# A change to a kernel

A Trainium2 kernel in Tile. Each change is traced through the code before it is run; then its result is given, and at the end why.

## The inputs

From the reference program:

~~~python
D_MODEL = 1024
BATCH = 1
SEQ = 512
DEPTH = 1
GRID_W = 64
CTX_LEN = 256
N_ADA = 6
HG_HEADS = 8
HG_DK = 128
HG_DV = 128
HG_CHUNK = 64
CONV_CH = 1024
CONV_K = 31
ATT_HEADS = 8
ATT_KV_HEADS = 4
ATT_GROUP = ATT_HEADS // ATT_KV_HEADS
HEAD_DIM = 128
ROPE_THETA = 10000.0
Q_BLOCK = 128
PEER_HEADS = 8
PEER_NKEYS = 128
PEER_EXPERTS = PEER_NKEYS * PEER_NKEYS
PEER_DQ = 256
PEER_TOPK = 16
PEER_BLOCK = 128
N_BRANCH = 3
EPS = 1e-6
ALPHA = (2 * DEPTH) ** 0.25
BETA = (8 * DEPTH) ** -0.25
IN_SPLITS = (
    ('hg_q', HG_HEADS * HG_DK),
    ('hg_f_fwd', HG_HEADS * HG_DK),
    ('hg_f_bwd', HG_HEADS * HG_DK),
    ('hg_i', HG_HEADS * HG_DV),
    ('hg_g', HG_HEADS * HG_DV),
    ('conv_glu', 2 * CONV_CH),
    ('att_q', ATT_HEADS * HEAD_DIM),
    ('att_k', ATT_KV_HEADS * HEAD_DIM),
    ('att_v', ATT_KV_HEADS * HEAD_DIM),
    ('merge_gate', N_BRANCH * D_MODEL),
)
IN_WIDTH = sum(w for _, w in IN_SPLITS)
_first_inputs = setup_inputs
~~~

The reference program's inputs, by name, type and shape:

~~~text
x: float32 [1, 512, 1024]
c: float32 [1, 1024]
ctx: float32 [1, 256, 1024]
c_ctx: float32 [1024]
w_ada: float32 [1, 1024, 6144]
b_ada: float32 [1, 6144]
w_in: float32 [1, 1024, 12288]
hg_lb_logits: float32 [1, 2, 1024]
hg_norm_g: float32 [1, 128]
w_hg_o: float32 [1, 1024, 1024]
conv_dw: float32 [1, 31, 1024]
conv_b: float32 [1, 1024]
conv_ln_g: float32 [1, 1024]
conv_ln_b: float32 [1, 1024]
w_conv_o: float32 [1, 1024, 1024]
att_qn_g: float32 [1, 128]
att_kn_g: float32 [1, 128]
w_att_o: float32 [1, 1024, 1024]
w_out: float32 [1, 1024, 1024]
ln1_g: float32 [1, 1024]
ln1_b: float32 [1, 1024]
peer_wq: float32 [1, 1024, 2048]
peer_k1: float32 [1, 128, 128]
peer_k2: float32 [1, 128, 128]
peer_u: float32 [1, 16384, 1024]
peer_v: float32 [1, 16384, 1024]
ln2_g: float32 [1, 1024]
ln2_b: float32 [1, 1024]
~~~

## The kernel

This version passes the check below. Parts that the changes do not touch are left out, as marked.

~~~python
from contextlib import ExitStack
import numpy as np
import concourse.bass as bass
import concourse.tile as tile
from concourse import mybir
from concourse.masks import make_identity
F32 = mybir.dt.float32
F32R = mybir.dt.float32r
I32 = mybir.dt.int32
U32 = mybir.dt.uint32
U8 = mybir.dt.uint8
BF16 = mybir.dt.bfloat16
F16 = mybir.dt.float16
GS = 2.0 ** 15
AF = mybir.ActivationFunctionType
ALU = mybir.AluOpType
AX = mybir.AxisListType
PSUM = bass.MemoryType.PSUM
T, TC, D, KT = 512, 256, 1024, 8
NB, NBC = T // 128, TC // 128
H = 8
NCAND = 50
TOPK = 16
EPS = 1e-6
ALPHA = 2 ** 0.25
TINY = float(np.finfo(np.float32).tiny)
LEVELS = (1, 2, 4, 8, 16, 32, 64)
Z_Q, Z_FF, Z_FB, Z_I, Z_G, Z_CA, Z_CG, Z_AQ, Z_AK, Z_AV, Z_MG = 0, 8, 16, 24, 32, 40, 48, 56, 64, 68, 72
# ... lines 29 to 31 left out
    def cols(w, n):
        w = w.reshape(KT, 128, w.shape[-1] // n, n)
        return np.ascontiguousarray(w.transpose(2, 1, 0, 3))
    def part(v):
        return np.ascontiguousarray(v.reshape(-1, 128).T)
# ... lines 37 to 78 left out
def body(tc, I, O):
    nc = tc.nc
    V, A, P, G = nc.vector, nc.scalar, nc.tensor, nc.gpsimd
    def dbg(name, src):
        if name in O:
            nc.sync.dma_start(O[name], src)
    def ap3(t, off, *dims):
        a = t[:]
        return bass.AP(tensor=a.tensor, offset=a.offset + off, ap=[list(a.ap[0])] + [list(d) for d in dims])
    def rowbc(src, n):
        return bass.AP(tensor=src.tensor, offset=src.offset, ap=[[0, 128], [1, n]])
    es = ExitStack()
    const = es.enter_context(tc.tile_pool(name="const", bufs=1))
    wes = ExitStack()
    wp = es.enter_context(tc.tile_pool(name="w", bufs=8))
    pms_ = ExitStack()
    pmm = pms_.enter_context(tc.tile_pool(name="pmm", bufs=3, space=PSUM))
    ident = const.tile([128, 128], F32, name="ident")
    make_identity(nc, ident)
    ones = const.tile([128, 1], F32, name="ones")
    V.memset(ones, 1.0)
    mhalf = const.tile([128, 8], F32, name="mhalf")
    V.memset(mhalf, -0.5)
    def wload(src, subs=(V, V), raw=None):
        raw = wp.tile([128, KT, 128], F32, name="wraw", bufs=3) if raw is None else raw
        nc.sync.dma_start(raw, src)
        his, los = [], []
        for i in range(2):
            r = raw[:, 4 * i:4 * i + 4, :]
            hi = wp.tile([128, 4, 128], F32R, name="whi")
            A.activation(hi, r, AF.Copy)
            lo = wp.tile([128, 4, 128], F32R, name="wlo")
            subs[i].tensor_sub(lo, r, hi.bitcast(F32))
            his.append(hi)
            los.append(lo)
        return his, los
    def split(hi, lo, src):
        A.activation(hi, src, AF.Copy)
        V.tensor_sub(lo, src, hi.bitcast(F32))
    def mm3(out, l, r, first, last):
        (lh, ll), (rh, rl) = l, r
        P.matmul(out, ll, rh, start=first, stop=False)
        P.matmul(out, lh, rl, start=False, stop=False)
        P.matmul(out, lh, rh, start=False, stop=last)
    def projT(out, w, x):
        for k in range(KT):
            mm3(out, [a[k // 4][:, k % 4, :] for a in w], [a[:, k, :] for a in x], k == 0, k == KT - 1)
    def pspow(out, ps, mul, tmp):
        V.tensor_scalar(tmp, ps, mul, EPS, op0=ALU.mult, op1=ALU.add)
        G.tensor_tensor(out, tmp, mhalf[:, :tmp.shape[-1]], op=ALU.pow)
    mod = const.tile([128, 48, 2], F32, name="mod")
    silc = const.tile([128, KT, 2], F32, name="silc")
    bada = const.tile([128, 48], F32, name="bada")
    cc = const.tile([128, KT, 2], F32, name="cc")
    nc.scalar.dma_start(cc, I['cc'])
    nc.scalar.dma_start(bada, I['b_ada'])
    A.activation(silc, cc, AF.Sigmoid)
    V.tensor_mul(silc, silc, cc)
    silp = const.tile([128, KT, 4], F32R, name="silp")
    V.tensor_copy(silp[:, :, 0:2], silc)
    V.tensor_sub(silp[:, :, 2:4], silc, silp[:, :, 0:2].bitcast(F32))
    comb = const.tile([128, 2], F32, name="comb")
    V.tensor_add(comb[:4, :], ident[:4, 0:2], ident[:4, 2:4])
    def ada_src(t, q_):
        return I['w_ada'][t, :, q_ * 2:q_ * 2 + 2, :].rearrange("p k (a e) -> p (k a) e", e=128)
    def ada(t, pool, row, rbufs, weights):
        ps = pmm.tile([128, 512], F32, name="mm")
        for q_ in range(4):
            his, los = weights(q_)
            for i in range(2):
                k = q_ * 2 + i
                hi, lo = [x[i].rearrange("p k e -> p (k e)") for x in (his, los)]
                P.matmul(ps[:4, :], silp[:, k, :], hi, start=k == 0, stop=False)
                P.matmul(ps[:2, :], silp[:, k, 0:2], lo, start=False, stop=k == KT - 1)
            if q_ < 3:
                yield
        row = pool.tile([128, 512], F32, name=row, bufs=rbufs)
        V.tensor_copy(row[:4, :], ps[:4, :])
        yield
        pt = pmm.tile([128, 4, 2], F32, name="mm")
        for i in range(4):
            P.matmul(pt[:, i, :], row[:4, i * 128:(i + 1) * 128], comb[:4, :], start=True, stop=True)
        V.tensor_tensor(mod[:, 4 * t:4 * t + 4, :], pt, bada[:, 4 * t:4 * t + 4, None].to_broadcast([128, 4, 2]), op=ALU.add)
        yield
    es1 = ExitStack()
    es2 = ExitStack()
    xp = es2.enter_context(tc.tile_pool(name="xp", bufs=1))
    xhl = [xp.tile([128, KT, T], F32R, name=n) for n in ("xh", "xl")]
    cxs = ExitStack()
    cx = cxs.enter_context(tc.tile_pool(name="cx", bufs=1))
    chl = [cx.tile([128, KT, TC], F32R, name=n) for n in ("ch", "cl")]
    css = ExitStack()
    cst = css.enter_context(tc.tile_pool(name="cst", bufs=1))
    masks = cst.tile([128, 7, 128], U8, name="masks")
    hgn = cst.tile([128, 1], F32, name="hgn")
    nc.scalar.dma_start(hgn, I['hg_g'])
    dw = cst.tile([128, KT, 31], F32, name="dw")
    nc.scalar.dma_start(dw, I['dw'])
    chan = {}
    for n in ('cb', 'clg', 'clb'):
        chan[n] = cst.tile([128, KT], F32, name=n)
        nc.scalar.dma_start(chan[n], I[n])
    hcs = ExitStack()
    hc = hcs.enter_context(tc.tile_pool(name="hc", bufs=1))
    og = hc.tile([128, H, T], F32, name="og")
    u = hc.tile([128, KT, T], F32, name="u")
    hs = ExitStack()
    hp = hs.enter_context(tc.tile_pool(name="hp", bufs=2))
    psc = hs.enter_context(tc.tile_pool(name="psc", bufs=2, space=PSUM))
    pms = hs.enter_context(tc.tile_pool(name="pms", bufs=3, space=PSUM))
    for half in range(2):
        ks = range(4 * half, 4 * half + 4)
        for t in (half, 2 + half):
            for _ in ada(t, hp, "sg", 2, lambda q_: wload(ada_src(t, q_), (V, V), hp.tile([128, KT, 128], F32, name=("F", "KS", "QP")[q_ % 3]))):
                pass
        V.tensor_scalar(mod[:, 8 + ks[0]:12 + ks[0], :], mod[:, 8 + ks[0]:12 + ks[0], :], 1.0, None, op0=ALU.add)
        for src, hl, j, n in (('xT', xhl, 0, T), ('cT', chl, 1, TC)):
            for k in ks:
                raw = hp.tile([128, T], F32, name="sg")
                nc.scalar.dma_start(raw[:, :n], I[src][:, k, :])
                xm = hp.tile([128, T], F32, name="KM")
                V.tensor_scalar(xm[:, :n], raw[:, :n], mod[:, 8 + k, j:j + 1], mod[:, k, j:j + 1], op0=ALU.mult, op1=ALU.add)
                split(hl[0][:, k, :], hl[1][:, k, :], xm[:, :n])
    mf = hp.tile([128, 7, 128], F32, name="F")
    nc.scalar.dma_start(mf, I['masks'])
    V.tensor_copy(masks, mf)
    lbl = cst.tile([128, 2, H], F32, name="lbl")
    nc.scalar.dma_start(lbl, I['lbl'])
    lbe = cst.tile([128, 2, H], F32, name="lbe")
    V.tensor_sub(lbe, lbl, lbl)
    A.activation(lbe, lbe, AF.Exp)
    lbp = cst.tile([128, 2, H], F32, name="lbp")
    V.reciprocal(lbp, lbe)
    V.tensor_mul(lbp, lbp, lbe)
    lb = cst.tile([128, 2, H], F32, name="lb")
    V.tensor_sub(lb, lbp, lbp)
    omlb = cst.tile([128, 2, H], F32, name="omlb")
    V.tensor_scalar(omlb, lb, -1.0, 1.0, op0=ALU.mult, op1=ALU.add)
    def gates(ps, h, d, f, k, n):
        s = hp.tile([128, T], F32, name="sg")
        A.activation(s[:, :n], ps, AF.Sigmoid)
        V.tensor_scalar(f, s[:, :n], omlb[:, d, h:h + 1], lb[:, d, h:h + 1], op0=ALU.mult, op1=ALU.add)
        V.tensor_scalar(f, f, TINY, None, op0=ALU.max)
        s = hp.tile([128, T], F32, name="sg")
        A.activation(s[:, :n], ps, AF.Sigmoid, scale=-1.0)
        V.tensor_scalar(k, s[:, :n], omlb[:, d, h:h + 1], None, op0=ALU.mult)
    def head(h, Vx, Vc):
        wq, wf, wb, wg = [wload(I['w_in'][z + h]) for z in (Z_Q, Z_FF, Z_FB, Z_G)]
        F = hp.tile([128, 2, T], F32, name="F")
        KS = hp.tile([128, 2, T], F32, name="KS")
        QP = hp.tile([128, 2, T], F32, name="QP")
        KT_ = hp.tile([128, 6, 128], F32, name="KTt")
        S = hp.tile([128, 2, NB, 128], F32, name="S")
        for d, w in ((0, wf), (1, wb)):
            ps = pmm.tile([128, T], F32, name="mm")
            projT(ps[:, :TC], w, chl)
            fc = hp.tile([128, TC], F32, name="fc")
            kc = hp.tile([128, TC], F32, name="kc")
            gates(ps[:, :TC], h, d, fc, kc, TC)
            sc = hp.tile([128, TC + 1], F32, name="scan")
            if d == 0:
                V.memset(sc[:, TC:TC + 1], 1.0)
                V.tensor_tensor_scan(ap3(sc, TC - 1, [-1, TC]), ap3(fc, TC - 1, [-1, TC]), ap3(fc, TC - 1, [-1, TC]),
                                     initial=1.0, op0=ALU.mult, op1=ALU.bypass)
                V.tensor_mul(kc, kc, sc[:, 1:])
            else:
                V.memset(sc[:, 0:1], 1.0)
                V.tensor_tensor_scan(sc[:, 1:], fc, fc, initial=1.0, op0=ALU.mult, op1=ALU.bypass)
                V.tensor_mul(kc, kc, sc[:, :TC])
            pt = pms.tile([128, NBC, 128], F32, name="ms")
            for b in range(NBC):
                P.transpose(pt[:, b, :], kc[:, b * 128:(b + 1) * 128], ident)
            kt = hp.tile([128, NBC, 128], F32, name="kct")
            A.activation(kt, pt, AF.Copy)
            ps = pms.tile([128, 128], F32, name="ms")
            for b in range(NBC):
                P.matmul(ps, kt[:, b, :], Vc[:, b, :], start=b == 0, stop=b == NBC - 1)
            V.tensor_copy(S[:, d, 0 if d == 0 else NB - 1, :], ps)
        for d, w in ((0, wf), (1, wb)):
            ps = pmm.tile([128, T], F32, name="mm")
            projT(ps, w, xhl)
            gates(ps, h, d, F[:, d, :], KS[:, d, :], T)
        ps = pmm.tile([128, T], F32, name="mm")
        projT(ps, wq, xhl)
        s = hp.tile([128, T], F32, name="sg")
        A.activation(s, ps, AF.Sigmoid)
        q = hp.tile([128, T], F32, name="q", bufs=1)
        V.tensor_mul(q, ps, s)
        for d in range(2):
            V.tensor_mul(QP[:, d, :], q, F[:, d, :])
        scT = hp.tile([128, NB, 128], F32, name="scT")
        KM = hp.tile([128, T], F32, name="KM")
        V.tensor_add(KM, KS[:, 0, :], KS[:, 1, :])
        ps = psc.tile([128, NB, 128], F32, name="sc")
# ... lines 273 to 276 left out
        for li, w_ in enumerate(LEVELS):
            n = T // w_
            KM = hp.tile([128, T], F32, name="KM")
            km4 = KM[:].rearrange("p (b x i) -> p b x i", x=2, i=w_)
            A.activation(km4, ap3(KS, 0, [2 * w_, n // 2], [T + w_, 2], [1, w_]), AF.Copy)
            ps = psc.tile([128, NB, 128], F32, name="sc")
# ... lines 283 to 290 left out
            nt = hp.tile([128, 2, n // 2], F32, name=f"tot{w_}", bufs=1)
            V.tensor_tensor(nt, ap3(tot, 0, [n, 2], [2, n // 2]), ap3(tot, 1, [n, 2], [2, n // 2]), op=ALU.mult)
            tot = nt
        for d in range(2):
            pt = pms.tile([128, 3, 128], F32, name="ms")
# ... lines 296 to 299 left out
        for d in range(2):
            for j in range(3):
                b = j if d == 0 else 3 - j
                nb = b + 1 if d == 0 else b - 1
                ps = pms.tile([128, 128], F32, name="ms")
                P.matmul(ps, KT_[:, 3 * d + b - d, :], Vx[:, b, :], start=True, stop=True)
                V.scalar_tensor_tensor(S[:, d, nb, :], S[:, d, b, :], tot[:, d, b:b + 1], ps, op0=ALU.mult, op1=ALU.add)
        oT = pms.tile([128, NB, 128], F32, name="ms")
# ... lines 308 to 312 left out
    def head_out(h, oT, wg):
        sq = hp.tile([128, T], F32, name="sg")
        A.activation(sq, oT, AF.Square)
        st = pms.tile([128, NB], F32, name="ms")
        for b in range(NB):
            P.matmul(st[:, b:b + 1], sq[:, b * 128:(b + 1) * 128], ones, start=True, stop=True)
        t1 = hp.tile([128, NB], F32, name="st1")
        rs = hp.tile([128, NB], F32, name="st2")
        pspow(rs, st, 1.0 / 128, t1)
        ps = pmm.tile([128, T], F32, name="mm")
        projT(ps, wg, xhl)
        s = hp.tile([128, T], F32, name="sg")
        A.activation(s, ps, AF.Sigmoid)
        V.scalar_tensor_tensor(s, ps, hgn, s, op0=ALU.mult, op1=ALU.mult)
        V.tensor_mul(s, oT, s)
        bc = pms.tile([128, NB, 128], F32, name="ms")
# ... lines 329 to 331 left out
    def conv(j):
        wg, wa = [wload(I['w_in'][z + j]) for z in (Z_CG, Z_CA)]
        ps = pmm.tile([128, T], F32, name="mm")
        projT(ps, wg, xhl)
        s = hp.tile([128, T], F32, name="sg")
        A.activation(s, ps, AF.Sigmoid)
        up = hp.tile([128, T + 30], F32, name="up")
        V.memset(up[:, :15], 0.0)
        V.memset(up[:, T + 15:], 0.0)
        ps = pmm.tile([128, T], F32, name="mm")
        projT(ps, wa, xhl)
        V.tensor_mul(up[:, 15:15 + T], ps, s)
        acc = u[:, j, :]
# ... lines 345 to 347 left out
    for h in range(H):
        w = wload(I['w_in'][Z_I + h])
        Vt = []
        for x, n in ((xhl, NB), (chl, NBC)):
            ps = pmm.tile([128, T], F32, name="mm")
            projT(ps[:, :n * 128], w, x)
            iT = hp.tile([128, T], F32, name="sg")
            A.activation(iT[:, :n * 128], ps[:, :n * 128], AF.Copy)
            pt = pms.tile([128, n, 128], F32, name="ms")
            for b in range(n):
                P.transpose(pt[:, b, :], iT[:, b * 128:(b + 1) * 128], ident)
            v = hp.tile([128, n, 128], F32, name=f"V{n}")
            A.activation(v, pt, AF.Copy)
            Vt.append(v)
        st = head(h, *Vt)
        conv(h)
        head_out(h, *st)
    hs.close()
    dbg('og', og)
    dbg('u', u)
    mx = ExitStack()
    mixp = mx.enter_context(tc.tile_pool(name="mixp", bufs=1, side="right"))
    mix = mixp.tile([128, KT, T], F32, name="mix")
    def merge(i, ohl, wname, pool, tmp="ms"):
        for j in range(KT):
            w = wload(I['w_in'][Z_MG + 8 * i + j])
            ps = pmm.tile([128, T], F32, name="mm")
            projT(ps, w, xhl)
            s = pool.tile([128, T], F32, name=tmp, bufs=2)
            A.activation(s, ps, AF.Sigmoid)
            w = wload(I[wname][j])
            ps = pmm.tile([128, T], F32, name="mm")
            projT(ps, w, ohl)
            if i == 0:
                V.tensor_mul(mix[:, j, :], ps, s)
            else:
                V.tensor_mul(s, ps, s)
                G.tensor_add(mix[:, j, :], mix[:, j, :], s)
    ms = ExitStack()
    mp = ms.enter_context(tc.tile_pool(name="mp", bufs=1))
    pst = ms.enter_context(tc.tile_pool(name="pst", bufs=2, space=PSUM))
    ohl = [mp.tile([128, KT, T], F32R, name=n) for n in ("ohi", "olo")]
    for j in range(KT):
        split(ohl[0][:, j, :], ohl[1][:, j, :], og[:, j, :])
    merge(0, ohl, 'w_hg_o', mp)
    def chan_mean(src, scale):
        st = pst.tile([128, NB], F32, name="st")
        for b in range(NB):
            for j in range(KT):
                P.matmul(st[:, b:b + 1], src[:, j, b * 128:(b + 1) * 128], ones, start=j == 0, stop=j == KT - 1)
        return st
    def bcast(cols):
        bc = pst.tile([128, NB, 128], F32, name="bc")
        for b in range(NB):
            P.matmul(bc[:, b, :], cols[:, b:b + 1].to_broadcast([128, 128]), ident, start=True, stop=True)
        return bc
    st = chan_mean(u, None)
    mu = mp.tile([128, NB], F32, name="mu")
    V.tensor_scalar(mu, st, 1.0 / D, None, op0=ALU.mult)
    bc = bcast(mu)
    sq = mp.tile([128, KT, T], F32, name="sq")
# ... lines 409 to 412 left out
    t1 = mp.tile([128, NB], F32, name="lt")
    rs = mp.tile([128, NB], F32, name="lrs")
    pspow(rs, st, 1.0 / D, t1)
    bc = bcast(rs)
    ohl = [mp.tile([128, KT, T], F32R, name=n) for n in ("ohi", "olo")]
    for j in range(KT):
# ... lines 419 to 421 left out
        s = mp.tile([128, T], F32, name="ms", bufs=2)
        A.activation(s, uj, AF.Sigmoid)
        V.tensor_mul(uj, uj, s)
        split(ohl[0][:, j, :], ohl[1][:, j, :], uj)
    merge(1, ohl, 'w_conv_o', mp)
    ms.close()
    hcs.close()
    css.close()
    pms_.close()
    oats = ExitStack()
    oat = oats.enter_context(tc.tile_pool(name="oat", bufs=1)).tile([128, H, T], F32, name="oat")
    ats = ExitStack()
    pmm = ats.enter_context(tc.tile_pool(name="pmm", bufs=2, space=PSUM))
    ap_ = ats.enter_context(tc.tile_pool(name="ap", bufs=2))
    pss = ats.enter_context(tc.tile_pool(name="pss", bufs=2, space=PSUM))
    ppt = ats.enter_context(tc.tile_pool(name="ppt", bufs=2, space=PSUM))
    cosT = ap_.tile([128, T], F32, name="cosT", bufs=1)
    sinT = ap_.tile([128, T], F32, name="sinT", bufs=1)
    swap = ap_.tile([128, 128], F32, name="swap", bufs=1)
    qng = ap_.tile([128, 2], F32, name="qng", bufs=1)
    for t_, n in ((cosT, 'cosT'), (sinT, 'sinT'), (swap, 'swap')):
        nc.scalar.dma_start(t_, I[n])
    nc.scalar.dma_start(qng[:, 0:1], I['att_qn_g'].rearrange("o d -> d o"))
    nc.scalar.dma_start(qng[:, 1:2], I['att_kn_g'].rearrange("o d -> d o"))
    identr = ap_.tile([128, 128], F32R, name="identr", bufs=1)
    V.tensor_copy(identr, ident)
    SC = 128 ** -0.5
    def square(ps, n):
        sq = ap_.tile([128, T], F32, name="asq", bufs=3)
        A.activation(sq[:, :n * 128], ps[:, :n * 128], AF.Square)
        return sq
    def stat(sq, n):
        st = pmm.tile([128, NB], F32, name="mm")
        for b in range(n):
            P.matmul(st[:, b:b + 1], sq[:, b * 128:(b + 1) * 128], ones, start=True, stop=True)
        t1 = ap_.tile([128, NB], F32, name="at", bufs=2)
        rs = ap_.tile([128, NB], F32, name="ars", bufs=5)
        pspow(rs[:, :n], st[:, :n], 1.0 / 128, t1[:, :n])
        return rs
    def rope(out, zg):
        rot = pmm.tile([128, T], F32, name="mm")
        P.matmul(rot, swap, zg, start=True, stop=True)
        r = ap_.tile([128, T], F32, name="asq", bufs=3)
        V.tensor_mul(r, rot, sinT)
        V.tensor_mul(out, zg, cosT)
        V.tensor_add(out, out, r)
    def bcast1(cols, n):
        bc = pmm.tile([128, NB, 128], F32, name="mm")
        for b in range(n):
            P.matmul(bc[:, b, :], cols[:, b:b + 1].to_broadcast([128, 128]), ident, start=True, stop=True)
        return bc[:].rearrange("p b t -> p (b t)")
    NS = NB + NBC
    ET = mybir.EngineType
    manual = {ET.PE, ET.DVE, ET.Activation, ET.Pool}
    order = ExitStack()
    order.enter_context(tc.manual_schedule(engines=manual))
    todo, ready = [], []
    ADA = {0: [4], 1: [5], 2: [6], 3: [7, 8, 9, 10, 11]}
    def want(z, *more):
        todo.extend([(I['w_in'][z], (G, G)) if isinstance(z, int) else (ada_src(z[0], q_), (G, G)) for z in (z,) + more
                     for q_ in range(1 if isinstance(z, int) else 4)])
    want(Z_AK, Z_AQ, Z_AV, Z_AQ + 1)
    for g in range(3):
        want((ADA[g][0],), Z_AK + g + 1, Z_AQ + 2 * g + 2, Z_AV + g + 1, Z_AQ + 2 * g + 3)
    want(*[(t,) for t in ADA[3]])
    def fetch_next(n=3):
        if todo and len(ready) < n:
            ready.append(wload(*todo.pop(0)))
    def feed():
        fetch_next(1)
        return ready.pop(0)
    kTs, Vas = {}, {}
    qT = [ap_.tile([128, T], F32R, name=n, bufs=1) for n in ("qh", "ql")]
    PT = [ap_.tile([128, NS, T], F32R, name=n, bufs=1) for n in ("PTh", "PTl")]
    SEG = ((xhl, NB, 0), (chl, NBC, NB))
    def key(g):
        kT = kTs[g] = [ap_.tile([128, T + TC], F32R, name=n) for n in ("kh", "kl")]
        w = feed()
        zs = []
        for x, n, o_ in SEG:
            ps = pmm.tile([128, T], F32, name="mm")
            for k in range(KT):
                mm3(ps[:, :n * 128], [a[k // 4][:, k % 4, :] for a in w], [a[:, k, :] for a in x], k == 0, k == KT - 1)
                if k == 3 and n == NB:
                    yield
            zg = ap_.tile([128, T], F32, name="zg", bufs=3)
            A.activation(zg[:, :n * 128], ps[:, :n * 128], AF.Copy, scale=qng[:, 1:2])
            zs.append((zg, square(ps, n)))
            yield
        rss = [stat(sq, n) for (x, n, o_), (zg, sq) in zip(SEG, zs)]
        yield
        for (x, n, o_), (zg, sq), rs in zip(SEG, zs, rss):
            k_ = ap_.tile([128, T], F32, name="qT", bufs=2)[:, :n * 128]
            if n == NB:
                rope(k_, zg)
                V.tensor_mul(k_, k_, bcast1(rs, n))
            else:
                V.tensor_mul(k_, zg[:, :n * 128], bcast1(rs, n)[:, :n * 128])
            sl = slice(o_ * 128, (o_ + n) * 128)
            split(kT[0][:, sl], kT[1][:, sl], k_)
            yield
    def value(g):
        Va = Vas[g] = [ap_.tile([128, NS, 128], F32R, name=n) for n in ("vh", "vl")]
        w = feed()
        vs = []
        for x, n, o_ in SEG:
            ps = pmm.tile([128, T], F32, name="mm")
            for k in range(KT):
                mm3(ps[:, :n * 128], [a[k // 4][:, k % 4, :] for a in w], [a[:, k, :] for a in x], k == 0, k == KT - 1)
                if k == 3 and n == NB:
                    yield
            vT = ap_.tile([128, T], F32, name="zg", bufs=3)
            A.activation(vT[:, :n * 128], ps[:, :n * 128], AF.Copy)
            vs.append(vT)
            yield
        for (x, n, o_), vT in zip(SEG, vs):
            pt = pmm.tile([128, NB, 128], F32, name="mm")
            for b in range(n):
                P.transpose(pt[:, b, :], vT[:, b * 128:(b + 1) * 128], ident)
            split(Va[0][:, o_:o_ + n, :], Va[1][:, o_:o_ + n, :], pt[:, :n, :])
            yield
    qs = {}
    def query(h):
        w = feed()
        ps = pmm.tile([128, T], F32, name="mm")
        for k in range(KT):
            mm3(ps, [a[k // 4][:, k % 4, :] for a in w], [a[:, k, :] for a in xhl], k == 0, k == KT - 1)
            if k % 2 and k < KT - 1:
                yield
        zg = ap_.tile([128, T], F32, name="zg", bufs=3)
        A.activation(zg, ps, AF.Copy, scale=qng[:, 0:1])
        sq = square(ps, NB)
        yield
        rs = stat(sq, NB)
        V.tensor_scalar(rs, rs, SC, None, op0=ALU.mult)
        yield
        qt = ap_.tile([128, T], F32, name="qT", bufs=2)
        rope(qt, zg)
        qs[h] = rs, qt
        yield
    def begin(h):
        split(qT[0], qT[1], qs[h][1])
    pb, sb = {}, {}
    def scores(h, b):
        S = sb[b] = pss.tile([128, T + TC], F32, name="S")
        for sl in (slice(0, T), slice(T, T + TC)):
            mm3(S[:, sl], [t_[:, b * 128:(b + 1) * 128] for t_ in qT], [t_[:, sl] for t_ in kTs[h // 2]], True, True)
    def softmax(h, b):
        rs = qs[h][0]
        S = sb.pop(b)
        m = ap_.tile([128, 1], F32, name="smax")
        V.tensor_reduce(m, S, axis=AX.X, op=ALU.max)
        V.tensor_scalar(m, m, rs[:, b:b + 1], -1.0, op0=ALU.mult, op1=ALU.mult)
        p_ = ap_.tile([128, T + TC], F32, name="P")
        sm = ap_.tile([128, 1], F32, name="ssum")
        A.activation(p_, S, AF.Exp, scale=rs[:, b:b + 1], bias=m, accum_out=sm)
        pb[b] = p_, sm
    def norm(h, b):
        p_, sm = pb[b]
        V.reciprocal(sm, sm)
        V.tensor_scalar(p_, p_, sm, None, op0=ALU.mult)
    def turn(b):
        p_ = pb.pop(b)[0]
        for q_ in range(2):
            pt = ppt.tile([128, 3, 128], F32, name="pt")
            for j in range(3):
                c = q_ * 3 + j
                P.transpose(pt[:, j, :], p_[:, c * 128:(c + 1) * 128], ident)
            o_ = [t_[:, q_ * 3:q_ * 3 + 3, b * 128:(b + 1) * 128] for t_ in PT]
            split(o_[0], o_[1], pt)
    def out(h):
        ps = pmm.tile([128, T], F32, name="mm")
        for s_ in range(NS):
            mm3(ps, [t_[:, s_, :] for t_ in Vas[h // 2]], [t_[:, s_, :] for t_ in PT], s_ == 0, s_ == NS - 1)
        A.activation(oat[:, h, :], ps, AF.Copy)
    def run(*gens):
        for g in gens:
            for _ in g:
                pass
    def go(*gens):
        for g in gens:
            next(g, None)
    def slot(n, early=(), late=(), end=(), pre=()):
        h, b = divmod(n, NB)
        if n + 1 < NB * H:
            softmax(*divmod(n + 1, NB))
        go(*pre)
        if n + 2 < NB * H:
            scores(*divmod(n + 2, NB))
        fetch_next()
        norm(h, b)
        if b == 0 and h:
            out(h - 1)
        go(*early)
        fetch_next()
        turn(b)
        go(*late)
        fetch_next()
        go(*end)
    def do(f, *x):
        f(*x)
        yield
    def adas(g):
        for t in ADA[g]:
            yield from ada(t, ap_, "asq", 3, lambda q_: feed())
    for _ in range(3):
        fetch_next()
    k_, qa, v_, qb = key(0), query(0), value(0), query(1)
    go(k_, k_, k_)
    fetch_next()
    go(qa, k_, qa, k_, qa, k_, qa)
    fetch_next()
    go(v_, qa, v_, qa)
    begin(0)
    go(v_)
    fetch_next()
    scores(0, 0)
    go(v_, qb, v_)
    softmax(0, 0)
    scores(0, 1)
    go(qb)
    for g in range(4):
        n = 8 * g
        a_ = adas(g)
        slot(n, (), (qb, qb))
        slot(n + 1, (qb, a_), (qb, a_), (do(begin, 2 * g + 1),))
        if g == 3:
            for i in range(2, 8):
                if i == 6:
                    order.close()
                slot(n + i, (a_,), (a_, a_), (), (a_,))
            run(a_)
            break
        k_, qa, v_ = key(g + 1), query(2 * g + 2), value(g + 1)
        slot(n + 2, (k_, a_), (k_,), (), (a_, a_))
        slot(n + 3, (k_,), (qa, qa))
        slot(n + 4, (), (qa, k_, qa))
        slot(n + 5, (qa, k_), (k_, qa, v_), (do(begin, 2 * g + 2),))
        qb = query(2 * g + 3)
        slot(n + 6, (v_,), (qb,), (), (v_,))
        slot(n + 7, (qb, v_), (v_,))
    out(H - 1)
    V.tensor_scalar(mod[:, 32:40, :], mod[:, 32:40, :], 1.0, None, op0=ALU.add)
    ats.close()
    pmm = wes.enter_context(tc.tile_pool(name="pmm", bufs=3, space=PSUM))
    m2s = ExitStack()
    m2 = m2s.enter_context(tc.tile_pool(name="m2", bufs=1))
    ohl = [m2.tile([128, KT, T], F32R, name=n) for n in ("ohi", "olo")]
    for j in range(KT):
        split(ohl[0][:, j, :], ohl[1][:, j, :], oat[:, j, :])
    merge(2, ohl, 'w_att_o', m2)
    m2s.close()
    oats.close()
    cxs.close()
    es2.close()
    dbg('mix', mix)
    ths = ExitStack()
    thp = ths.enter_context(tc.tile_pool(name="thp", bufs=1))
    thl = [thp.tile([128, KT, T], F32R, name=n) for n in ("th", "tl")]
    ops = ExitStack()
    op = ops.enter_context(tc.tile_pool(name="op", bufs=2))
    x1 = op.tile([128, NB, D], F32, name="x1", bufs=1)
    ptr = ops.enter_context(tc.tile_pool(name="ptr", bufs=3, space=PSUM))
    ohl = [op.tile([128, KT, T], F32R, name=n, bufs=1) for n in ("ohi", "olo")]
    for j in range(KT):
        split(ohl[0][:, j, :], ohl[1][:, j, :], mix[:, j, :])
    mx.close()
    x1p = es1.enter_context(tc.tile_pool(name="x1p", bufs=1, side="right"))
    thd = [x1p.tile([128, KT, T - 128], F32R, name=n) for n in ("thd", "tld")]
    ttok = x1p.tile([128, D], F32, name="ttok")
    x1d = tc.dram_tile([NB, 128, D], F32, name="x1d")
    lnr = [op.tile([128, D], F32, name=n, bufs=1) for n in ("l1g", "l1b")]
    nc.scalar.dma_start(lnr[0], rowbc(I['ln1_g'], D))
    nc.scalar.dma_start(lnr[1], rowbc(I['ln1_b'], D))
    for j in range(KT):
        w = wload(I['w_out'][j])
        ps = pmm.tile([128, T], F32, name="mm")
        projT(ps, w, ohl)
        xr = op.tile([128, T], F32, name="xr")
        nc.scalar.dma_start(xr, I['xT'][:, j, :])
        A.activation(xr, xr, AF.Copy, scale=ALPHA)
        y = op.tile([128, T], F32, name="y")
        V.scalar_tensor_tensor(y, ps, mod[:, 16 + j, 0:1], xr, op0=ALU.mult, op1=ALU.add)
        pt = ptr.tile([128, NB, 128], F32, name="pt")
        for b in range(NB):
            P.transpose(pt[:, b, :], y[:, b * 128:(b + 1) * 128], ident)
        A.activation(x1[:, :, j * 128:(j + 1) * 128], pt, AF.Copy)
    def layer_norm(xb, g_, b_, pool):
        st = pool.tile([128, 2, 6], F32, name="bst")
        for i in range(2):
            V.bn_stats(st[:, i, :], xb[:, i * 512:(i + 1) * 512])
        mv = pool.tile([128, 2], F32, name="bmv")
        V.bn_aggr(mv, st)
        rs = pool.tile([128, 1], F32, name="brs")
        pspow(rs, mv[:, 1:2], 1.0, mv[:, 1:2])
        V.tensor_scalar(xb, xb, mv[:, 0:1], rs, op0=ALU.subtract, op1=ALU.mult)
        V.tensor_mul(xb, xb, g_)
        V.tensor_add(xb, xb, b_)
    for b in range(NB):
        xb = x1[:, b, :]
        layer_norm(xb, lnr[0], lnr[1], op)
        nc.scalar.dma_start(x1d[b], xb)
        for q_ in range(2):
            pt = ptr.tile([128, NB, 128], F32, name="pt")
            for i in range(4):
                j = q_ * 4 + i
                P.transpose(pt[:, i, :], xb[:, j * 128:(j + 1) * 128], ident)
            tf = op.tile([128, 4, 128], F32, name="tf")
            for i in range(4):
                j = q_ * 4 + i
                V.tensor_scalar(tf[:, i, :], pt[:, i, :], mod[:, 32 + j, 0:1], mod[:, 24 + j, 0:1], op0=ALU.mult, op1=ALU.add)
            sl = (slice(None), slice(q_ * 4, q_ * 4 + 4), slice(b * 128, b * 128 + 128))
            split(thl[0][sl], thl[1][sl], tf)
            if b == 0:
                pt = ptr.tile([128, NB, 128], F32, name="pt")
                for i in range(4):
                    P.transpose(pt[:, i, :], tf[:, i, :], ident)
                A.activation(ttok[:, q_ * 512:(q_ + 1) * 512], pt, AF.Copy)
    dbg('x1', x1)
    dbg('ttok', ttok)
    ops.close()
    NS_ = H * TOPK
    TD = T - 128
    HI = 32
    GT = 8
    NA = 28
    NEG = -3.0e38
    order = ExitStack()
    order.enter_context(tc.manual_schedule(engines=manual))
    gap = es1.enter_context(tc.tile_pool(name="gap", bufs=1, side="right"))
    tks = ExitStack()
    tk = tks.enter_context(tc.tile_pool(name="tk", bufs=2))
    psk = tks.enter_context(tc.tile_pool(name="psk", bufs=4, space=PSUM))
    io8 = gap.tile([128, 128, GT], F16, name="io8")
    arun = gap.tile([128, HI, TD], F32, name="gt")
    exf = tk.tile([128, NB, H, TOPK], F32, name="exf", bufs=1)
    gat = tk.tile([128, NB, H, TOPK], F32, name="gat", bufs=1)
    keys = tk.tile([128, 2, 128], F32, name="keys", bufs=1)
    nc.sync.dma_start(keys, I['k12T'])
    iraw = tk.tile([128, 128], F32, name="iraw", bufs=1)
    nc.sync.dma_start(iraw, I['iota'])
    iotaf = tk.tile([128, NCAND, TOPK], F32, name="eq", bufs=4)
    nc.sync.dma_start(iotaf, I['iotac'].rearrange("p (c k) -> p c k", k=TOPK))
    iotac = tk.tile([128, NCAND, TOPK], BF16, name="iotac", bufs=1)
    vrows = I['v'].rearrange("(a b) d -> a b d", b=128)
    UV = {}
    def fetch(item):
        kind, i = item
        src = {'q': I['wq'], 'u': I['uT'], 'v': None}[kind]
        src = vrows[:, i, :] if kind == 'v' else src[i]
        if kind != 'q':
            src = src.rearrange("p (k e) -> p k e", e=128)
        UV[item] = wload(src, SUBS[kind])
    def activations(pool, name, i2, dst):
        ps = pool.tile([128, TD], F32, name=name)
        projT(ps, UV.pop(('u', i2)), thd)
        A.activation(dst, ps, AF.Gelu_apprx_tanh)
    AHEAD = [1, 3, 5]
    items = []
    for h in range(H):
        items += [('q', 2 * h), ('q', 2 * h + 1)]
        if h in AHEAD:
            items += [('u', AHEAD.index(h))]
    items += [('u', i) for i in range(len(AHEAD), NA)]
    SUBS = {'q': (G, G), 'u': (G, G)}
    pos = [0, 0]
    def ahead(n):
        while pos[0] < min(pos[1] + n, len(items)):
            fetch(items[pos[0]])
            pos[0] += 1
    late = []
    def next_item(pool, name):
        if pos[1] == len(items):
            return
        ahead(3)
# ... lines 797 to 800 left out
        else:
            ps = pool.tile([128, T], F32, name=name)
            projT(ps, UV.pop((kind, i)), thl)
            qT = tk.tile([128, T], F32, name="pq")
            A.activation(qT, ps, AF.Copy)
        while late:
            late.pop()()
        if kind == 'q':
            def scores():
                sc = psk.tile([128, NB, 128], F32, name="sk")
                for b in range(NB):
                    P.matmul(sc[:, b, :], qT[:, b * 128:(b + 1) * 128], keys[:, i % 2, :], start=True, stop=True)
                score[i] = sc
            late.append(scores)
    score = {}
    ahead(2)
# ... lines 817 to 821 left out
    def equal(h, b, cf, pay):
        eb = tk.tile([128, NCAND, TOPK], BF16, name="eb", bufs=4)
        V.tensor_tensor(eb, iotac, cf[:, b:b + 1, :].to_broadcast([128, NCAND, TOPK]), op=ALU.is_equal)
        return h, b, eb, pay
    def pick(h, b, eb, pay):
        eq = tk.tile([128, NCAND, TOPK], F32, name="eq", bufs=4)
        G.tensor_tensor(eq, eb, pay[:, b, :, None].to_broadcast([128, NCAND, TOPK]), op=ALU.mult)
        return h, b, eq
    def total(h, b, eq):
        if b % 2:
            V.tensor_reduce(exf[:, b, h, :], eq[:].rearrange("p c k -> p k c"), axis=AX.X, op=ALU.add)
        else:
            for k in range(TOPK):
                ej = tk.tile([128, NCAND], F32, name="ej")
                A.activation(ej, eq[:, :, k], AF.Copy, accum_out=exf[:, b, h, k:k + 1])
    stage = [[], [], []]
    def decodes():
        new, stage[0] = stage[0][:2], stage[0][2:]
        for x in stage[2]:
            total(*x)
        stage[2] = [pick(*x) for x in stage[1]]
        stage[1] = [equal(*x) for x in new]
    def best(a_, i_, src, wk):
        R = range(NB)
        for b in R:
            V.max(a_[:, b, :8], src[:, b, :])
        for b in R:
            V.max_index(i_[:, b, :8], a_[:, b, :8], src[:, b, :])
        for b in R:
            V.match_replace(out=wk[:, b, :], in_to_replace=a_[:, b, :8], in_values=src[:, b, :], imm_value=NEG)
        for b in R:
            V.max(a_[:, b, 8:], wk[:, b, :])
        for b in R:
            V.max_index(i_[:, b, 8:], a_[:, b, 8:], wk[:, b, :])
    def best_keys(h, s_, vv, ix):
        wk = tk.tile([128, NB, 128], F32, name="wk", bufs=1)
        best(vv[:, s_], ix[:, s_], score.pop(2 * h + s_), wk)
    next_item(pmm, "mm")
    for h in range(H):
        vv = tk.tile([128, 2, NB, TOPK], F32, name="vv")
        ii = tk.tile([128, 2, NB, TOPK], F32, name="ii")
        ix = tk.tile([128, 2, NB, TOPK], U32, name="ix")
        next_item(pmm, "mm")
        best_keys(h, 0, vv, ix)
        decodes()
        for _ in range(2 if h in AHEAD else 1):
            next_item(pmm, "mm")
        best_keys(h, 1, vv, ix)
        decodes()
        V.tensor_copy(ii, ix)
        V.tensor_scalar(ii[:, 0], ii[:, 0], 128.0, None, op0=ALU.mult)
        cand = tk.tile([128, NB, NCAND], F32, name="cand")
        pay = tk.tile([128, NB, NCAND], F32, name="pay")
# ... lines 875 to 883 left out
        ci = tk.tile([128, NB, TOPK], U32, name="ci")
        best(top, ci, cand, cand)
        cf = tk.tile([128, NB, TOPK], BF16, name="cf")
        V.tensor_copy(cf, ci)
        stage[0] += [(h, b, cf, pay) for b in range(NB)]
    TR = [3, 2, 2, 2]
    for n in TR[:2]:
        for _ in range(n):
            next_item(pmm, "mm")
        decodes()
    sm = tk.tile([128, NB, H], F32, name="gsum", bufs=1)
# ... lines 895 to 897 left out
    V.tensor_reduce(sm, gat, axis=AX.X, op=ALU.add)
    V.reciprocal(sm, sm)
    V.tensor_tensor(gat, gat, sm[:, :, :, None].to_broadcast([128, NB, H, TOPK]), op=ALU.mult)
    for n in TR[2:]:
        for _ in range(n):
            next_item(pmm, "mm")
        decodes()
    dbg('exf', exf)
    dbg('gat', gat)
    idx0 = x1p.tile([128, NS_], I32, name="idx0")
    g0 = x1p.tile([128, NS_], F32, name="g0")
    islot = x1p.tile([128, 2, TD], F16, name="islot")
    gslot = x1p.tile([128, 2, TD], F16, name="gslot")
    ei = tk.tile([128, NB - 1, NS_], I32, name="ei", bufs=1)
    V.tensor_copy(ei, exf[:, 1:].rearrange("p b h k -> p b (h k)"))
    e2 = tk.tile([128, 2, NB - 1, NS_], I32, name="e2", bufs=1)
    V.tensor_scalar(e2[:, 0], ei, 7, None, op0=ALU.logical_shift_right)
    V.tensor_scalar(e2[:, 1], ei, 127, None, op0=ALU.bitwise_and)
    ef = tk.tile([128, 2, NB - 1, NS_], F32, name="ef", bufs=1)
    V.tensor_copy(ef, e2)
    for b in range(1, NB):
        pt = psk.tile([128, 3, 128], F32, name="sk")
# ... lines 920 to 924 left out
        gr = tk.tile([128, 128], F32, name="gr")
# ... lines 926 to 929 left out
    V.tensor_copy(g0, gat[:, 0].rearrange("p h k -> p (h k)"))
    tks.close()
    ths.close()
    pes = ExitStack()
    pp = pes.enter_context(tc.tile_pool(name="pp", bufs=2))
    pgs = ExitStack()
    pg = pgs.enter_context(tc.tile_pool(name="pg", bufs=2, space=PSUM))
    ysb = pp.tile([128, D], F32, name="ysb", bufs=1)
    act = pp.tile([128, NS_], F32, name="act", bufs=1)
    class Gates:
        def __init__(self, c, gt, t0, pool):
            self.c, self.gt, self.t0, self.pool, self.ops = c, gt, t0, pool, []
        def onehots(self, u_):
            t1, c = self.t0 + u_ * GT, self.c
            o1 = pp.tile([128, 128, GT], F16, name="o1")
            V.tensor_tensor(o1, io8, islot[:, 0:1, t1:t1 + GT].to_broadcast([128, 128, GT]), op=ALU.is_equal)
            o2 = pp.tile([128, HI, GT], F16, name="o2", bufs=1)
            V.tensor_tensor(o2, io8[:, c * HI:(c + 1) * HI, :], islot[:, 1:2, t1:t1 + GT].to_broadcast([128, HI, GT]),
                            op=ALU.is_equal)
            o3 = pp.tile([128, 2, HI, GT], F16, name="o3")
            V.tensor_tensor(o3, o2[:, None].to_broadcast([128, 2, HI, GT]),
                            gslot[:, :, None, t1:t1 + GT].to_broadcast([128, 2, HI, GT]), op=ALU.mult)
            self.ops.append((o1, o3))
        def products(self, u_):
            if u_ == 0:
                self.ps = self.pool.tile([128, 2 * GT, HI], F32, name="pa")
            o1, o3 = self.ops[u_]
            for i in range(GT):
                for j in range(2):
                    P.matmul(self.ps[:, u_ * GT + i, :], o1[:, :, i], o3[:, j, :, i], start=j == 0, stop=j == 1)
        def copy(self):
            o = self.gt[:, :, self.t0:self.t0 + 2 * GT].rearrange("p i t -> p t i")
            A.activation(o, self.ps, AF.Copy, scale=1.0 / GS)
    steps = TD // (2 * GT)
    def gate_steps(c, pool):
        gt = gap.tile([128, HI, TD], F32, name="gt") if c % 2 else pp.tile([128, HI, TD], F32, name="gt", bufs=1)
        return gt, [Gates(c, gt, 2 * GT * i, pool) for i in range(steps)]
    gt0, build = gate_steps(0, pg)
    def parts():
        while pos[1] < len(items):
# ... lines 970 to 972 left out
            ps = pmm.tile([128, T], F32, name="mm")
            w = UV.pop(('u', i2))
            for k in range(KT):
                mm3(ps[:, :TD], [a[k // 4][:, k % 4, :] for a in w], [a[:, k, :] for a in thd], k == 0, k == KT - 1)
                if k % 2 and k < KT - 1:
                    yield
            A.activation(arun[:, i2, :], ps[:, :TD], AF.Gelu_apprx_tanh)
            yield
    run = parts()
    for x in build:
        for u_ in range(2):
            x.onehots(u_)
            next(run, None)
            x.products(u_)
        x.copy()
    SUBS.update(u=(V, V), v=(V, G))
    ph = {}
    def halves(i2, a_):
        ph[i2] = [pp.tile([128, TD], F32R, name=n) for n in ("ph", "pl")]
        split(ph[i2][0], ph[i2][1], a_)
    def gate(i0, i1):
        V.tensor_mul(gt0[:, i0:i1, :], gt0[:, i0:i1, :], arun[:, i0:i1, :])
# ... lines 995 to 998 left out
    fetch(('v', 1))
    for _ in run:
        pass
    pgs.close()
    wes.close()
    pacc = pes.enter_context(tc.tile_pool(name="pacc", bufs=1, space=PSUM))
    pa = pes.enter_context(tc.tile_pool(name="pa", bufs=2, space=PSUM))
    acc = [pacc.tile([128, 512], F32, name=f"acc{i}") for i in range(2 * (NB - 1))]
    rows = {}
    def row(n):
        if n < 2 * NS_:
            r = pp.tile([128, D], F32, name="raw", bufs=3)
            G.indirect_dma_start(out=r, out_offset=None, in_=I['u'] if n < NS_ else I['v'],
                                 in_offset=bass.IndirectOffsetOnAxis(ap=idx0[:, n % NS_:n % NS_ + 1], axis=0))
            rows[n] = r
# ... lines 1014 to 1016 left out
    def gather_step():
# ... lines 1018 to 1026 left out
        elif s_ == 0:
            V.tensor_scalar(ysb, r, act[:, 0:1], None, op0=ALU.mult)
        else:
            V.scalar_tensor_tensor(ysb, r, act[:, s_:s_ + 1], ysb, op0=ALU.mult, op1=ALU.add)
        row(n + 3 - 1)
        gathered[0] += 1
    NT = 128
    chunk = {0: gt0}
    gates = {}
    budget = [2.7 if i < NA else 4.9 for i in range(NT)]
    GC = 25
    rho = (3 * GC + NS_ * 2.4) / sum(budget) * 1.03
    spent = [0.0, 0.0]
    begun, copies = [], []
    def products():
        while begun:
            x = begun.pop(0)
            x.products(0)
            x.products(1)
            copies.append(x)
    def flush():
        while copies:
            copies.pop(0).copy()
    def gate_step():
        products()
        x = build.pop(0)
        x.onehots(0)
        x.onehots(1)
        begun.append(x)
    for i in range(NT):
        c = i // HI
        if i % HI == 0 and c + 1 < NT // HI:
            chunk[c + 1], build = gate_steps(c + 1, pa)
            built = 0
        spent[0] += budget[i]
        todo = []
        if c + 1 < NT // HI:
            S0 = 0 if c else (NA + 3) // 4
            cb = budget[c * HI:(c + 1) * HI]
            want = min(1.0, sum(cb[S0:i % HI + 1]) / sum(cb[S0:HI - 2])) * steps
# ... lines 1067 to 1075 left out
        def some(n):
            for f in todo[:n]:
                f()
            del todo[:n]
        n = i + 1
        if NA <= n < NT:
            if n + 1 < NT:
                fetch(('u', n + 1))
            a_ = pp.tile([128, TD], F32, name="a")
            ps = pa.tile([128, TD], F32, name="pa")
# ... lines 1086 to 1113 left out
    fin = pp.tile([128, HI, TD], F32, name="gt", bufs=1)[:].rearrange("p i t -> p (i t)")
# ... lines 1115 to 1118 left out
    for q_ in range(2):
        ps = pa.tile([128, 4, 128], F32, name="pa")
# ... lines 1121 to 1123 left out
    for b in range(NB):
        xb, y = fin[3 + b], fin[7 + b]
        nc.sync.dma_start(xb, x1d[b])
        st = pp.tile([128, 2, 6], F32, name="bst")
# ... lines 1128 to 1132 left out
        mv = pp.tile([128, 2], F32, name="bmv")
        V.bn_aggr(mv, st)
        rs = pp.tile([128, 1], F32, name="brs")
# ... lines 1136 to 1146 left out
def kernel(**inputs):
# ... lines 1148 to 1150 left out
    arrays, I = {}, {}
    for name, a in host_layout(inputs).items():
        arrays[f"in_{name}_dram"] = a
        I[name] = nc.dram_tensor(f"in_{name}_dram", a.shape, mybir.dt.from_np(a.dtype), kind="ExternalInput").ap()
    out = nc.dram_tensor("out_0_dram", (NB, 128, D), F32, kind="ExternalOutput").ap()
# ... lines 1156 to 1160 left out
~~~

## The check

Each version is built for the chip and then run in the instruction-level simulator with its race detector on. The run must end, and the outputs must be finite and agree with the reference within bounds. A version can fail by a data race, a semaphore race, a deadlock, NaN or inf, wrong values, a read of memory that it has not written, or a refusal by the build. The simulator fills memory that was never written with NaN and refuses most reads of bytes that still belong to an earlier tile. Tile gives a tile its slot at its first write; tiles of one tag take their slots in the order in which the code first writes them, while other ready work may be reordered; a deadlock over slots is found when the kernel is built.

## Change 1, to the kernel above

~~~diff
--- before.py
+++ after.py
@@ -476,14 +476,15 @@
     order = ExitStack()
     order.enter_context(tc.manual_schedule(engines=manual))
     todo, ready = [], []
-    ADA = {0: [4], 1: [5], 2: [6], 3: [7, 8, 9, 10, 11]}
-    def want(z, *more):
-        todo.extend([(I['w_in'][z], (G, G)) if isinstance(z, int) else (ada_src(z[0], q_), (G, G)) for z in (z,) + more
-                     for q_ in range(1 if isinstance(z, int) else 4)])
+    ADA = {0: [4], 1: [5], 2: [6], 3: [7], 4: [8, 9]}
+    def want(*zs):
+        todo.extend([(I['w_in'][z], (G, G)) if isinstance(z, int) else (ada_src(z[0], q_), (G, G)) if isinstance(z, tuple) and len(z) == 1 and isinstance(z[0], int) else (z[0], (G, G)) if isinstance(z, tuple) else (z, (V, V))
+                     for z in zs for q_ in range(4 if isinstance(z, tuple) and isinstance(z[0], int) else 1)])
     want(Z_AK, Z_AQ, Z_AV, Z_AQ + 1)
     for g in range(3):
         want((ADA[g][0],), Z_AK + g + 1, Z_AQ + 2 * g + 2, Z_AV + g + 1, Z_AQ + 2 * g + 3)
     want(*[(t,) for t in ADA[3]])
+    want(*[Z_MG + 16 + j for j in range(KT)])
     def fetch_next(n=3):
         if todo and len(ready) < n:
             ready.append(wload(*todo.pop(0)))
@@ -618,6 +619,9 @@
         go(*late)
         fetch_next()
         go(*end)
+    def chain(gens):
+        for g in gens:
+            yield from g
     def do(f, *x):
         f(*x)
         yield
@@ -640,17 +644,35 @@
     softmax(0, 0)
     scores(0, 1)
     go(qb)
+    sg = []
+    def mgate(j):
+        w = feed()
+        ps = pmm.tile([128, T], F32, name="mm")
+        for k in range(KT):
+            mm3(ps, [a[k // 4][:, k % 4, :] for a in w], [a[:, k, :] for a in xhl], k == 0, k == KT - 1)
+            if k % 2 and k < KT - 1:
+                yield
+        s = ap_.tile([128, T], F32, name=("zg", "qT", "asq")[j % 3 if j < 6 else (0, 2)[j - 6]], bufs=(3, 2, 3)[j % 3 if j < 6 else (0, 2)[j - 6]])
+        A.activation(s, ps, AF.Sigmoid)
+        sg.append(s)
+        yield
+    ohl = ([None] * KT, [None] * KT)
     for g in range(4):
         n = 8 * g
         a_ = adas(g)
         slot(n, (), (qb, qb))
         slot(n + 1, (qb, a_), (qb, a_), (do(begin, 2 * g + 1),))
         if g == 3:
+            m_ = chain([mgate(j) for j in range(KT)])
+            for h in range(2):
+                for i, nm in ((0, "kh"), (1, "kl")) if h == 0 else ((0, "vh"), (1, "vl")):
+                    t_ = ap_.tile([128, T + TC] if h == 0 else [128, NS, 128], F32R, name=nm)
+                    ohl[i][h] = t_[:, :T] if h == 0 else t_[:, :NB, :].rearrange("p n e -> p (n e)")
             for i in range(2, 8):
-                if i == 6:
-                    order.close()
-                slot(n + i, (a_,), (a_, a_), (), (a_,))
-            run(a_)
+                slot(n + i, (m_, m_), (m_, m_), (), (a_, a_) if i == 2 else (a_, m_) if i == 3 else (m_, m_))
+            for h in range(2):
+                split(ohl[0][h], ohl[1][h], oat[:, h, :])
+            run(a_, m_)
             break
         k_, qa, v_ = key(g + 1), query(2 * g + 2), value(g + 1)
         slot(n + 2, (k_, a_), (k_,), (), (a_, a_))
@@ -660,18 +682,34 @@
         qb = query(2 * g + 3)
         slot(n + 6, (v_,), (qb,), (), (v_,))
         slot(n + 7, (qb, v_), (v_,))
+    a_ = adas(4)
+    want(*[x for j in range(4) for x in (I['w_att_o'][2 * j], (ada_src(8 + j // 2, 2 * j % 4),), (ada_src(8 + j // 2, 2 * j % 4 + 1),), I['w_att_o'][2 * j + 1])])
     out(H - 1)
+    fetch_next()
+    fetch_next()
+    PT = [ap_.tile([128, NS, T], F32R, name=n, bufs=1) for n in ("PTh", "PTl")]
+    for h in range(2, H):
+        for i in range(2):
+            ohl[i][h] = PT[i][:, h - 2, :]
+        split(ohl[0][h], ohl[1][h], oat[:, h, :])
+    for j in range(KT):
+        if j % 2:
+            go(a_, a_)
+            if j % 4 == 3:
+                go(a_)
+        w = feed()
+        ps = pmm.tile([128, T], F32, name="mm")
+        for k in range(KT):
+            mm3(ps, [a[k // 4][:, k % 4, :] for a in w], [a[k] for a in ohl], k == 0, k == KT - 1)
+            if k % 2 == 1:
+                fetch_next()
+        V.tensor_mul(sg[j], ps, sg[j])
+        G.tensor_add(mix[:, j, :], mix[:, j, :], sg[j])
     V.tensor_scalar(mod[:, 32:40, :], mod[:, 32:40, :], 1.0, None, op0=ALU.add)
+    order.close()
     ats.close()
+    oats.close()
     pmm = wes.enter_context(tc.tile_pool(name="pmm", bufs=3, space=PSUM))
-    m2s = ExitStack()
-    m2 = m2s.enter_context(tc.tile_pool(name="m2", bufs=1))
-    ohl = [m2.tile([128, KT, T], F32R, name=n) for n in ("ohi", "olo")]
-    for j in range(KT):
-        split(ohl[0][:, j, :], ohl[1][:, j, :], oat[:, j, :])
-    merge(2, ohl, 'w_att_o', m2)
-    m2s.close()
-    oats.close()
     cxs.close()
     es2.close()
     dbg('mix', mix)
@@ -693,6 +731,7 @@
     lnr = [op.tile([128, D], F32, name=n, bufs=1) for n in ("l1g", "l1b")]
     nc.scalar.dma_start(lnr[0], rowbc(I['ln1_g'], D))
     nc.scalar.dma_start(lnr[1], rowbc(I['ln1_b'], D))
+    late = [ada(t, op, "xr", 2, lambda q_, t=t: wload(ada_src(t, q_))) for t in (10, 11)]
     for j in range(KT):
         w = wload(I['w_out'][j])
         ps = pmm.tile([128, T], F32, name="mm")
@@ -719,6 +758,8 @@
         V.tensor_add(xb, xb, b_)
     for b in range(NB):
         xb = x1[:, b, :]
+        for _ in range(3 - b % 2):
+            next(late[b // 2])
         layer_norm(xb, lnr[0], lnr[1], op)
         nc.scalar.dma_start(x1d[b], xb)
         for q_ in range(2):
~~~

### Trace

1. Hunks in order.
- Work list: `ADA` now ends in `3: [7], 4: [8, 9]`. `want` accepts ints, `(t,)`, `(AP,)` and bare APs. Eight merge-gate weights are queued.
- `chain` is a new generator helper.
- `mgate(j)` uses tag "mm" (PSUM, 2 slots) and tags zg/qT/asq for eight sigmoid tiles. In group 3, new tiles of kh, kl, vh, vl are made. The slot loop is rewritten and the close of `order` moves.
- After `out(H - 1)`: new PTh/PTl tiles, output projection and sum into `mix`, `adas(4)` interleaved. The pool m2 is gone.
- `late`: ada for t=10, 11 in pool `op`, tag xr, stepped in the layer-norm loop.

2. Does `want` build the right items? An int gives `I['w_in'][z]`, once. `(t,)` gives `ada_src(t, q_)` four times. `(AP,)` fails the int test on `z[0]`, so it gives `(z[0], (G, G))` once. A bare AP gives `(z, (V, V))` once, and `z[0]` is not evaluated because `isinstance(z, tuple)` is false. `Z_MG + 16 + j` equals merge's `Z_MG + 8 * i + j` at i=2. Correct.

3. Do generator steps and queue order agree in group 3? `ada` takes five nexts: q0, q1, q2, q3+row, pt. Slot 25 gives two. Slot 26's `pre` gives two and slot 27's `pre` gives the fifth. The last ada weight is fed in slot 26 `pre`, before the first `m_` in that slot's `early`, matching the list. An `mgate` takes four nexts (k=1, 3, 5, end), so eight take 32. Slot 26 gives 4, slot 27 gives 5, slots 28 to 31 give 6 each: 33. All eight finish, and `run(a_, m_)` finds nothing.

4. Can the gate tiles lose their slots? j=0, 3, 6 take zg (3 slots); j=1, 4 take qT (2); j=2, 5, 7 take asq (3). For j=6 the index is `(0, 2)[0]` = 0, for j=7 it is 2, and the bufs expression uses the same index, so counts match earlier uses. All eight stay live until the projection. The qT slots held `qs[6][1]` and `qs[7][1]`; `begin(7)` at the end of slot 25 is the last reader, before mgate(1) writes in slot 27. Query(7) finishes its zg and asq tiles in slot 25 as well. The asq row of ada 7 is last read by pt in slot 27, before mgate(2).

5. The row tiles of `adas(4)` also use asq, with all three slots full. Does one wait on something later? Steps are: j=1 two, j=3 three, j=5 two, j=7 three. Row 8 is written at j=3, before the j=3 projection, and `sg[2]` had its last read in `G.tensor_add` at j=2. Row 9 is written at j=7; `sg[5]` and row 8 are free by then, and `sg[7]` is kept. Both waits point backwards in the fixed order.

6. PSUM tag "mm" with 2 slots. Slot 25: ada 7's sum plus the short stat or rope tile is 2. Slot 26: `pre` finishes ada's sum before mgate(0) opens. Slot 27: pt is consumed before mgate(1) starts. Slot 28: a gate sum plus `out(6)` is 2. Final loop: ada's sum from j=1 to j=3 plus one projection is 2; at j=3 the row copy frees the sum before pt, and the j=2 projection has already been read. No third live tile. Each is its own bank, so a `start=True` in one cannot clear another's written-bits, as the Trainium skill's PSUM page ties the clear to one bank.

7. Weight slots: whi and wlo have 8 tiles each, i.e. four weights. `fetch_next` stops at three ready, and only one gate or projection is in progress; ada consumes its weight within its step. Maximum 3 + 1 = 4, exactly fitting. Projection j=0: ready is two after the two fetches, feed leaves one, k=1 and k=3 raise it to three; k=5 and k=7 do nothing. j=1: ada pops two, feed pops o1, then three fetches refill. Fine.

8. Does the final queue match consumption? Queue: o0, (8,0), (8,1), o1, o2, (8,2), (8,3), o3, o4, (9,0), (9,1), o5, o6, (9,2), (9,3), o7. Consumption: j=0 o0; j=1 8q0, 8q1, o1; j=2 o2; j=3 8q2, 8q3, o3; then the same for 9. Every place agrees. The list was empty before, since mgate(7) took the last gate weight.

9. The reused attention tiles. The new kh/kl need a free slot out of 2: `kTs[2]` was last read by head 5's scores, while `kTs[3]` lives on. The new vh/vl need `Vas[2]`, last read in `out(5)`. Their first writes are the splits of heads 0 and 1 after slot 31. `t_[:, :T]` is 512 wide; `t_[:, :NB, :]` merges 4x128 contiguous values into 512. The unwritten tails are never read. `oat` heads 0 and 1 were written by `out(0)` and `out(1)`.

10. New PT after `out(H - 1)`: one slot, old tile last read by that call's matmuls, already emitted. `turn` and `out` see the rebound name but are not called again. Heads 2..7 map to rows 0..5 of NS=6. `[a[k] for a in ohl]` gives head k for contraction block k, as the removed code did. Operands are F32R in both pairs, the `ohl` pair written by `split`.

11. `mix` gets `ps * sigmoid` added by GpSimd from SBUF tiles; the PSUM operand stays on VectorE, as the Trainium skill's PSUM page requires. VectorE reads one PSUM input and one SBUF input.

12. Modulation columns: t=7 fills 28..31; t=8, 9 fill 32..39, complete at j=7, before `mod[:, 32:40, :]` gets its 1.0. t=10, 11 fill 40..47. `late` gets 3+2 nexts each, five for five yields, so no StopIteration. `ada` looks up `pmm` when run, giving the reopened 3-slot pool. The row uses xr with bufs 2, shape 512 wide as xr. The readers of columns 40..47 are in lines left out near the end; the printed lines before them use only 16..39.

13. Pool order: `order.close()`, `ats.close()`, `oats.close()`, then `cxs`, `es2` follows the nesting. The PSUM pool opens after ats's PSUM pools close. m2 is removed and no tag grows, so space does not rise.

14. Keeping the manual order through the end: every wait found goes to an earlier instruction, including VectorE lo-subtractions placed ahead of the `tensor_mul` of the same j, which need hi tiles whose slots were freed by emitted matmuls. No cycle.

15. No fault was found. The riskiest new access is the ada row in tag asq while gate tiles fill it; it is closed by `if j % 2: go(a_, a_)` with the extra step only at j=3 and 7, after `sg[2]` and `sg[5]` are consumed. The forecast is a pass.

Verdict before the run: it passes the check (chance of passing: 88 in 100).

### Result

The version passed the check.

## Why change 1 passed

A near version deadlocked:

~~~text
DeadlockException: Deadlock detected!
Tile mm_7604 (needed by I-7605, InstMatmult from kernel.py::543) is waiting for a slot of tag 'mm' (without tag= or offset=, a tile's tag is its name) of pool 'pmm' (bufs=2); all of that tag's slots are held by mm_7521, mm_7548.
Tile wraw_7786 (needed by I-7787, InstDMACopy from kernel.py::104) is waiting for a slot of tag 'wraw' (without tag= or offset=, a tile's tag is its name) of pool 'w' (bufs=3); all of that tag's slots are held by wraw_7617, wraw_7650, wraw_7753.
If the tiles on a line above must be live at the same time, raise bufs= for their tag or give some of them another tag.
  line 1194, in kernel: with tile.TileContext(nc) as tc:
~~~

From that version to this one (the hunks that bear on the fault; 2 others are left out):

~~~diff
--- before.py
+++ after.py
@@ -477,13 +477,11 @@
     order.enter_context(tc.manual_schedule(engines=manual))
     todo, ready = [], []
-    ADA = {0: [4, 6], 1: [5, 7], 2: [8], 3: [9]}
-    def want(z, *more):
-        todo.extend([(I['w_in'][z], (G, G)) if isinstance(z, int) else (ada_src(z[0], q_), (G, G)) if isinstance(z, tuple) else (z, (V, G))
-                     for z in (z,) + more for q_ in range(4 if isinstance(z, tuple) else 1)])
+    ADA = {0: [4], 1: [5], 2: [6], 3: [7], 4: [8, 9]}
+    def want(*zs):
+        todo.extend([(I['w_in'][z], (G, G)) if isinstance(z, int) else (ada_src(z[0], q_), (G, G)) if isinstance(z, tuple) and len(z) == 1 and isinstance(z[0], int) else (z[0], (G, G)) if isinstance(z, tuple) else (z, (V, V))
+                     for z in zs for q_ in range(4 if isinstance(z, tuple) and isinstance(z[0], int) else 1)])
     want(Z_AK, Z_AQ, Z_AV, Z_AQ + 1)
     for g in range(3):
         want((ADA[g][0],), Z_AK + g + 1, Z_AQ + 2 * g + 2, Z_AV + g + 1, Z_AQ + 2 * g + 3)
-        if g < 2:
-            want((ADA[g][1],))
     want(*[(t,) for t in ADA[3]])
     want(*[Z_MG + 16 + j for j in range(KT)])
@@ -683,11 +681,11 @@
         slot(n + 5, (qa, k_), (k_, qa, v_), (do(begin, 2 * g + 2),))
         qb = query(2 * g + 3)
-        slot(n + 6, (v_, a_), (qb, a_), (), (v_,))
-        slot(n + 7, (qb, v_, a_), (v_, a_), (), (a_,))
-    want(*[I['w_att_o'][j] for j in range(KT)])
+        slot(n + 6, (v_,), (qb,), (), (v_,))
+        slot(n + 7, (qb, v_), (v_,))
+    a_ = adas(4)
+    want(*[x for j in range(4) for x in (I['w_att_o'][2 * j], (ada_src(8 + j // 2, 2 * j % 4),), (ada_src(8 + j // 2, 2 * j % 4 + 1),), I['w_att_o'][2 * j + 1])])
     out(H - 1)
     fetch_next()
     fetch_next()
-    V.tensor_scalar(mod[:, 32:40, :], mod[:, 32:40, :], 1.0, None, op0=ALU.add)
     PT = [ap_.tile([128, NS, T], F32R, name=n, bufs=1) for n in ("PTh", "PTl")]
     for h in range(2, H):
~~~

The resource that ran out is `pmm` with `bufs=2` under `manual_schedule`. In groups 0 to 2 of the passing version each `ADA[g]` holds one t. Its five steps are two in slot n+1, two in the `pre` of slot n+2 and the last in the early part of slot n+2. At `slot(n + 7, (qb, v_), (v_,))` only the open query sum and value's `pt` need mm: two tiles.

The near version had `0: [4, 6]` and added `a_` to slots n+6 and n+7. In group 0, t=6 opens its sum in slot 6 early and qb opens in slot 6 late. In slot 7, `pre` runs t=6's q2 and early runs qb's second step (k=3), leaving both sums open. Then `v_` reaches `P.transpose(pt[:, b, :], vT...` before the `a_` that would copy the row. That is a third tile.

Counting lines from the hunk headers puts 543 of that file on this transpose. The message names mm_7604 waiting on mm_7521 and mm_7548. It does not say what these two are; by the order above they are ada's sum and qb's. The stuck wraw load is likely downstream. The deciding rule, two slots per tag and a third tile needed before either is released in the fixed order, comes from the message and the code. The build stops, so nothing reaches a chip.

The trace in hindsight. The forecast was right. Step 6 is the step that bears on the near version's fault; its mm count is sound for slots 25 to 28 and the final loop. It never counted slots n+6 and n+7 of groups 0 to 2, the slots in which the near version fails, though "No third live tile" sounds general. The omission did no harm here, because change 1 leaves `ADA[0]` to `ADA[2]` and the slot calls of those groups as they were in the kernel that passed.

Step 12 is false: "the printed lines before them use only 16..39". Earlier lines read `mod[:, 8 + k, j:j + 1]` and `mod[:, k, j:j + 1]`, columns 0 to 15; 16..39 holds only after attention. Step 12 also rests on left-out lines for the readers of 40..47.

The pass settles, for the simulator, the doubts on asq reuse, weight order and the late ada steps.

To carry over. When a generator that holds a PSUM tile across yields is interleaved under a manual order, count the open tiles of its tag at every slot of every group against `bufs`, including groups whose slot calls did not change but whose generator contents did.
